# A change to a kernel

A Trainium2 kernel in raw Bass. Each change is traced through the code before it is run; then its result is given, and at the end why.

## The inputs

From the reference program:

~~~python
D_MODEL = 1024
BATCH = 1
SEQ = 256
DEPTH = 2
HEAD_DIM = 64
Q_BLOCK = 128
GLA_HEADS = 4
GLA_DK = 64
GLA_DV = 128
GLA_GATE_RANK = 16
GLA_GATE_TAU = 16.0
GLA_CHUNK = 64
DSA_HEADS = 8
IDX_HEADS = 8
IDX_DIM = 64
DSA_TOPK_MAX = 256
FOX_HEADS = 8
FORGET_BIAS_MEAN = 2.0
DIL_HEADS = 8
DIL_PATTERNS = ((128, 1), (512, 4), (2048, 16))
REL_BUCKETS = 32
REL_MAX_DIST = 2048
REL_HEADS = 8
D_FF = 2816
N_EXPERTS = 8
TOP_K = 2
D_FF_EXPERT = 3584
ALPHA = (2 * DEPTH) ** 0.25
BETA = (8 * DEPTH) ** -0.25
LN_EPS = 1e-5
AB_SPLITS = (GLA_HEADS * GLA_DK, GLA_HEADS * GLA_DK, GLA_HEADS * GLA_DV, GLA_HEADS * GLA_DV, GLA_GATE_RANK,
             DSA_HEADS * HEAD_DIM, DSA_HEADS * HEAD_DIM, DSA_HEADS * HEAD_DIM,
             IDX_HEADS * IDX_DIM, IDX_DIM, IDX_HEADS)
CD_SPLITS = (FOX_HEADS * HEAD_DIM, FOX_HEADS * HEAD_DIM, FOX_HEADS * HEAD_DIM, FOX_HEADS,
             DIL_HEADS * HEAD_DIM, DIL_HEADS * HEAD_DIM, DIL_HEADS * HEAD_DIM)
W_AB = sum(AB_SPLITS)
def setup_inputs(seed=0):
    out = dict(first_inputs(seed))
    for name, value in second_inputs(seed + 1).items():
        if name != "x":
            out[name + "_2"] = value
    return out
def setup_inputs(seed=0):
    import zlib
    import numpy as np
    out = dict(_drawn_inputs(seed))
    spreads = {}
    factors = {'b_gate_a': 4.054,
     'g_norm_a': 8.0,
     'b_forget': 33.664,
     'mix_norm_g_2': 5.167,
     'conv_b_2': 9.813,
     'conv_ln_g_2': 18.81,
     'conv_ln_b_2': 19.562,
     'ffn_norm_g_2': 3.972,
     'final_norm_g_2': 7.738}
    for name, (base, spread) in spreads.items():
        noise = np.random.default_rng([zlib.crc32(name.encode()), seed]).standard_normal(out[name].shape)
        drawn = base * np.exp(spread * noise) if base else spread * noise
        out[name] = jnp.asarray(drawn.astype(out[name].dtype))
    for name, factor in factors.items():
        out[name] = (out[name] * factor).astype(out[name].dtype)
    return out
~~~

## The kernel

This version passes the check below. Parts that the changes do not touch are left out, as marked.

~~~python
import concourse.bass as bass
from concourse import mybir
from contextlib import ExitStack
F32 = mybir.dt.float32
F32R = mybir.dt.float32r
I32 = mybir.dt.int32
U32 = mybir.dt.uint32
ALU = mybir.AluOpType
ACT = mybir.ActivationFunctionType
AX = mybir.AxisListType
P = 128
T = 256
TT = T // P
D = 1024
KT = D // P
H = 8
HD = 64
# ... lines 18 to 27 left out
REL = 384
CONV = 31
# ... lines 30 to 35 left out
NARROW = 168
# ... lines 37 to 45 left out
    return up_unit(c + 1) if c < NCH_M - 1 else L_BODY - 5
SILU_AT = [up_unit(c) + 1 + AHEAD for c in range(NCH_M)]
GATE_AT = [up_unit(c) + 3 + AHEAD for c in range(NCH_M)]
COPY_AT = [turn_unit(c) + AHEAD + (c < NCH_M - 1) for c in range(NCH_M)]
ADDED_AT = [5, 5, 6, 6]
# ... lines 51 to 62 stand in the diff
          mix_norm_g_2, w_in_2, rel_bias_2, conv_w_2, conv_b_2, conv_ln_g_2, conv_ln_b_2, w_out_2,
          ffn_norm_g_2, w_gate_2, w_up_2, w_down_2, final_norm_g_2,
          c_ident, c_cum, c_causal, c_iota, c_onehot, c_rowadd, c_rowsel, out):
    ctx = ExitStack()
    with ctx:
        def sb(name, shape, dt=F32):
            return ctx.enter_context(nc.sbuf_tensor(name, shape, dt))
        def sem(name):
            return ctx.enter_context(nc.semaphore(name))
# ... lines 72 to 76 left out
        xTh = sb("xTh", [P, KT, T], F32R)
        xTl = sb("xTl", [P, KT, T], F32R)
        wnh = sb("wnh", [P, KT * NARROW], F32R)
        wnl = sb("wnl", [P, KT * NARROW], F32R)
        lnw = sb("lnw", [P, 2, D])
        y = sb("y", [P, TT, D])
        ident = sb("ident", [P, P])
        cum = sb("cum", [P, TT, T])
        causal = sb("causal", [P, T])
# ... lines 86 to 88 left out
        bias = sb("bias", [P, H, T])
        bforget = sb("bforget", [8, 1])
        gnorm = sb("gnorm", [P, P])
        cw = sb("cw", [P, 4, 32])
        third_low_at = nc.sbuf_base
        tq = sb("tq", [P, 4, T])
        nr = sb("nr", [P, TT, 512])
        wl3 = nc.alloc_sbuf_tensor_at("wl3", [P, UW], F32R, offset=third_low_at)
        tk = sb("tk", [P, 4, T])
        nv = sb("nv", [P, TT, 512])
        ta = sb("ta", [P, 4, T])
        tb = sb("tb", [P, 4, T])
        nw = sb("nw", [P, TT, 512])
# ... lines 102 to 107 left out
        lg = sb("lg", [P, 2, 512])
        third_at = nc.sbuf_base
        pr = sb("pr", [P, 2, 512])
        pT = sb("pT", [P, 2, 512])
# ... lines 112 to 124 left out
        psum = ctx.enter_context(nc.psum_tensor("psum", [P, 8, 512], F32))
        bank = [psum[:, i, :] for i in range(8)]
        def pair_banks(i, n):
            return psum[:, 2 * (i % 2):2 * (i % 2) + 2, 0:n]
        rel_dram = nc.dram_tensor("rel_scratch", (3, P, H, REL), F32, kind="Internal").ap()
# ... lines 130 to 137 left out
        nvf = nv.rearrange("p t n -> p (t n)")
        gko = nvf[:, 0:768].rearrange("p (c t) -> p c t", c=2)
        wnraw = yf[:, 0:KT * NARROW]
        def early(w):
            return w[:, 0:KT * 152].rearrange("p (k n) -> p k n", k=KT)
# ... lines 143 to 148 stand in the diff
        convg = score.rearrange("p t n -> p (t n)")
        convb = gnat.rearrange("p t n -> p (t n)")
        mixg = lg.rearrange("p a n -> p (a n)")
        hs = tk[:, 0:2, :]
        hn = tk[:, 2:4, :]
        mTh, mTl = (w[:, 0:8 * P].rearrange("p (c f t) -> p c f t", c=2, f=4) for w in (wnh, wnl))
        mh = tk.rearrange("p c t -> p (c t)")[:, 0:FM]
# ... lines 156 to 160 left out
        negmax = small[:, 0:4]
        rsum = small[:, 8:40]
        rinv = small[:, 240:256]
# ... lines 164 to 177 left out
        lf = small[:, 192:208]
# ... lines 179 to 184 left out
        nfT = gnat[0:8, 0, :]
# ... lines 186 to 188 left out
        split_used = [sem("halves_used_0"), sem("halves_used_1")]
# ... lines 190 to 197 left out
        late_in = sem("late_constants")
        rel_out = sem("rel_rows_out")
        rel_in = [sem(f"rel_bias_in_{i}") for i in range(3)]
# ... lines 201 to 204 left out
        step_done = sem("step_done")
        step_evac = sem("step_copied")
# ... lines 207 to 211 left out
        ls_b = sem("log_sigmoid_ready")
# ... lines 213 to 220 left out
        a_scores = sem("scores_ready")
        a_max = sem("max_ready")
        a_exp = sem("probs_ready")
        a_tr = sem("probs_transposed")
# ... lines 225 to 231 stand in the diff
        x_ready = sem("norm_ready")
        sums_first = sem("sums_first_tile_ready")
        rs_ask = sem("variance_ready")
        rs_got = sem("rstd_ready")
# ... lines 236 to 267 left out
        conv_in = sem("conv_in_ready")
        conv_done = sem("conv_done")
# ... lines 270 to 273 left out
        v_chain = sem("vector_chain")
# ... lines 275 to 300 left out
            def at(self, s, n, more=0, rounds=0):
                self.s, self.n, self.more, self.rounds = s, n, more, rounds
        upad = gA[:, :, 0:CONV - 1 + T]
# ... lines 304 to 385 left out
        def _(pe):
            halves = Split()
            steps = [0]
            trs = [0]
            fresh = []
            sums = [0]
            freed = []
            def first_of(ins):
                if freed:
                    ins.then_inc(freed.pop(), 1)
            def split_unit(form):
                u_, loads, i, n = halves.place()
                pe.wait_ge(taken[halves.s][u_], loads)
                w_h, w_l = upper_half[i], lower_half[i]
                if form == "cols":
                    return (w_h.rearrange("p (k n) -> p k n", k=KT), w_l.rearrange("p (k n) -> p k n", k=KT))
                return (w_h.rearrange("p (k n) -> p k n", k=2), w_l.rearrange("p (k n) -> p k n", k=2))
            def split_done():
                freed.append(split_used[halves.s])
            def thirds(o, ws, xs, first, final, turned=False):
                a, b_ = (ws, xs) if not turned else (xs, ws)
                last = pe.matmul(o, a[0], b_[0], start=first, stop=False)
                first_of(last)
                pe.matmul(o, a[0], b_[1], start=False, stop=False)
                return pe.matmul(o, a[1], b_[0], start=False, stop=final)
            def step_bank():
                j = steps[0]
                steps[0] += 1
# ... lines 414 to 423 stand in the diff
                        last = thirds(ps[:, c * T:(c + 1) * T], (h_[:, k, n], l_[:, k, n]), (xTh[:, k, :], xTl[:, k, :]),
# ... lines 425 to 434 stand in the diff
                                      k == 0, k == KT - 1, turned=True)
                last.then_inc(step_done, 1)
                split_done()
            def narrow(part, c0, n):
                ps = step_bank()
                for k in range(KT):
# ... lines 441 to 443 left out
                last.then_inc(step_done, 1)
                pe.wait_ge(step_evac, steps[0])
                ps = step_bank()
                for t in range(TT):
                    last = pe.transpose(ps[:, t * n:(t + 1) * n], nt[0:n, t * P:(t + 1) * P], ident[0:n, 0:n])
                last.then_inc(step_done, 1)
            def transposes(src, n=None, ks=range(KT)):
                for t in range(TT):
                    if n == 0:
                        pe.wait_ge(x_in_sem[t], 16)
                    elif n is not None:
                        pe.wait_ge(x_ready if t else x_half, n)
                    for k in ks:
                        last = pe.transpose(bank[k // 2][:, (k % 2) * T + t * P:(k % 2) * T + (t + 1) * P],
                                            src[:, t, k * P:(k + 1) * P], ident[:, :])
                        first_of(last)
                        if t == 1 and k % 2 == 1:
                            last.then_inc(tr_done, 1)
                fresh.append((trs[0], ks))
                trs[0] += len(ks) // 2
            def need(k):
                if fresh and k % 2 == 0:
                    before, ks = fresh[0]
# ... lines 467 to 469 left out
            def attention(a, q, k, v, between=None, masked=False, forget=False):
                def scores(g):
                    i = g - 8 * a
                    t, hp, n = i // 4, i % 4, P * (i // 4 + 1)
                    if g >= 2:
                        pe.wait_ge(a_max, g - 1)
                    for hh in range(2):
                        rows = slice(HD * hh, HD * hh + HD)
# ... lines 478 to 488 left out
                def turn(g):
                    t = (g - 8 * a) // 4
                    pe.wait_ge(a_exp, g + 1)
                    if g >= 2:
                        pe.wait_ge(a_pT, g - 1)
# ... lines 494 to 499 left out
                    last.then_inc(a_tr, 1)
                def values(g):
                    i = g - 8 * a
                    t, hp = i // 4, i % 4
                    pe.wait_ge(a_pT, g + 1)
                    if hp == 0 and a > 0:
                        pe.wait_ge(a_done, 2 * (a - 1) + t + 1)
# ... lines 507 to 512 left out
                    last.then_inc(a_pv, 1)
                for g in range(8 * a, 8 * a + 10):
                    if g < 8 * a + 8:
                        scores(g)
                    if g == 8 * a + 1 and between is not None:
                        between()
                        pe.wait_ge(step_evac, steps[0])
                    if 8 * a < g <= 8 * a + 8:
# ... lines 521 to 526 stand in the diff
                    h_, l_ = split_unit("rows")
                    for kk, t in ([(kk, t) for kk in range(2) for t in range(TT)] if j < 3 else
                                  [(kk, t) for t in range(TT) for kk in range(2)]):
                        k = 2 * j + kk
                        if t == 0:
                            need(k)
                        m = slice(t * P, (t + 1) * P)
                        for n in range(2):
                            c = slice(n * 512, (n + 1) * 512)
                            last = thirds(bank[4 + 2 * t + n][:, :], (h_[:, kk, c], l_[:, kk, c]),
                                          (xTh[:, k, m], xTl[:, k, m]), k == 0, k == KT - 1, turned=True)
                        if k == KT - 1:
                            last.then_inc(sums_done if t else sums_first, 1)
                    split_done()
                sums[0] += 3 in js
            def up(s, ft, shift=0):
                for w in range(2):
                    h_, l_ = split_unit("cols")
                    for f in range(2):
                        ps = bank[(ft + f) % 4]
# ... lines 547 to 556 left out
            def down(s, c, first, final, shift=0):
                h_, l_ = split_unit("rows")
# ... lines 559 to 612 left out
            for i in range(8):
# ... lines 614 to 618 left out
                for hh in range(2):
                    rows = slice(HD * hh, HD * hh + HD)
# ... lines 621 to 626 left out
            ps = step_bank()
# ... lines 628 to 655 left out
            pe.wait_ge(step_evac, 14)
# ... lines 657 to 664 left out
            def values_projected():
# ... lines 666 to 670 left out
            pe.wait_ge(step_evac, steps[0])
            pe.wait_ge(mask_ready, 1)
            attention(0, tq, tk, nv, values_projected_0, masked=True)
            pe.wait_ge(a_done, 2)
            transposes(u)
            out_projection()
            transposes(x, 1)
# ... lines 678 to 703 stand in the diff
            pe.wait_ge(route_ready, 1)
            ps = step_bank()
            pe.matmul(ps[:, 0:8], cum[:, 0, 0:P], chosen[:, 0:8], start=True, stop=True)
            pe.matmul(ps[:, 8:16], cum[:, 0, P:T], chosen[:, 0:8], start=True, stop=False)
            pe.matmul(ps[:, 8:16], cum[:, 1, P:T], chosen[:, 8:16], start=False, stop=True)
            pe.matmul(ps[0:1, 16:24], ones[:, 0:1], chosen[:, 0:8], start=True, stop=False)
            pe.matmul(ps[0:1, 16:24], ones[:, 0:1], chosen[:, 8:16], start=False, stop=True).then_inc(step_done, 1)
# ... lines 711 to 726 left out
            pe.wait_ge(step_evac, steps[0])
# ... lines 728 to 735 left out
            def expert_up(c, w, j, e):
                if c >= 1 and j == 0:
                    pe.wait_ge(m_gate if w else m_silu, e * NCH_M + c)
                h_, l_ = unit("wide")
# ... lines 740 to 757 left out
            def expert_down(c, e):
                for j in range(2):
                    h_, l_ = unit("rows")
# ... lines 761 to 810 left out
            pe.wait_ge(late_in, 80)
            for i in range(4):
                if i == 0:
                    ps = step_bank()
                last = pe.transpose(ps[:, i * 32:(i + 1) * 32], convw[:, i * P:(i + 1) * P], ident[0:32, 0:32])
            last.then_inc(step_done, 1)
            halves.at(0, LENGTHS[0], trips * L_BODY, trips * (L_BODY // UNITS))
            for _ in range(AHEAD):
                proj_transposed()
            halves.at(1, 0)
            for _ in range(5):
# ... lines 822 to 828 stand in the diff
                    last = pe.transpose(ps[:, c * P:(c + 1) * P], ta[:, c, t * P:(t + 1) * P], ident[:, :])
                last.then_inc(step_done, 1)
            pe.wait_ge(a_done, 8)
            transposes(u, ks=range(4))
            out_projection(range(2))
            pe.wait_ge(conv_out, 2)
            transposes(u, ks=range(4, KT))
# ... lines 836 to 839 left out
        def _(act):
            steps = [0]
            trs = [0]
            chain = [0]
            def link(ins):
                chain[0] += 1
                ins.then_inc(a_chain, 1)
                act.wait_ge(a_chain, chain[0])
            def load(dst, src):
                act.dma_start(dst, src).then_inc(consts_in, 16)
            halves = Split()
            def upper(after=None, count=0):
                u_, loads, i, n = halves.place()
                s_ = halves.s
                act.wait_ge(landed[s_][u_], loads * 16)
                if after is not None:
                    act.wait_ge(after, count)
                elif not isinstance(n, int) or n >= 2:
                    act.wait_ge(split_used[s_], n - 1)
                act.activation(upper_half[i], ring[:, u_, :], ACT.Copy).then_inc(hi_ready[s_], 1)
            def copy_transposed(gs=range(4)):
                for g in gs:
                    trs[0] += 1
                    act.wait_ge(tr_done, trs[0])
                    act.activation(xTh[:, 2 * g:2 * g + 2, :], bank[g].rearrange("p (k t) -> p k t", k=2),
                                   ACT.Copy).then_inc(tr_evac, 1)
# ... lines 866 to 870 left out
            def copy_step(dst, func=ACT.Copy, scale=1.0):
                act.activation(dst, step_out().rearrange("p (k t) -> p k t", k=2), func,
                               scale=scale).then_inc(step_evac, 1)
            def log_sigmoid_parts(ps, z, a):
# ... lines 875 to 878 left out
                act.activation(a, a, ACT.Ln, bias=1.0).then_inc(ls_a, 1)
            def attention(a, between=None):
                def exps(g):
                    t, hp, n = (g - 8 * a) // 4, (g - 8 * a) % 4, P * ((g - 8 * a) // 4 + 1)
                    act.wait_ge(a_max, g + 1)
                    if g >= 2:
                        act.wait_ge(a_tr, g - 1)
                    for hh in range(2):
                        col = (a % 2) * 16 + t * 8 + 2 * hp + hh
                        last = act.activation(pr[:, g % 2, hh * T:hh * T + n], lg[:, g % 2, hh * T:hh * T + n],
                                              ACT.Exp, bias=negmax[:, 2 * (g % 2) + hh:2 * (g % 2) + hh + 1],
                                              accum_out=rsum[:, col:col + 1])
                    last.then_inc(a_exp, 1)
                def copy(g):
                    t = (g - 8 * a) // 4
                    act.wait_ge(a_tr, g + 1)
                    if g >= 2:
                        act.wait_ge(a_pv, g - 1)
                    dst = pT[:, g % 2, :].rearrange("p (h s t) -> p h s t", h=2, s=2)[:, :, 0:t + 1, :]
                    src = bank[6 + g % 2].rearrange("p (h s t) -> p h s t", h=2, s=2)[:, :, 0:t + 1, :]
                    act.activation(dst, src, ACT.Copy).then_inc(a_pT, 1)
                if a >= 2:
                    act.wait_ge(a_done, 2 * (a - 1))
                for g in range(8 * a, 8 * a + 9):
                    if g < 8 * a + 8:
                        exps(g)
                    if g == 8 * a + 1 and between is not None:
# ... lines 906 to 911 stand in the diff
                ft = 2 * c
                for f in range(2):
                    act.wait_ge(up_done[s], ft + f + 1 + shift)
                    if ft + f >= 2:
                        act.wait_ge(gated[s], ft + f - 1 + shift)
                    act.activation(hs[:, f, :], bank[(ft + f) % 4][:, 0:T], ACT.Silu).then_inc(silu_done[s], 1)
                upper()
                for f in range(2):
# ... lines 920 to 922 left out
                    act.activation(hTh[:, c % 2, f, :], hn[:, f, :], ACT.Copy).then_inc(h_high[s], 1)
# ... lines 924 to 980 left out
            for c in range(2):
# ... lines 982 to 984 left out
                for j in range(4):
# ... lines 986 to 989 left out
                    if j > 0:
# ... lines 991 to 993 left out
                        last = act.activation(gko[:, c, o:o + 64 * j], gT[:, c, 0:64 * j], ACT.Exp,
                                              bias=gT[:, c, b_:b_ + 1], scale=-1.0)
# ... lines 996 to 1006 left out
            def copies(*dsts):
                for dst in dsts:
                    copy_step(dst)
                    upper()
# ... lines 1011 to 1013 left out
            upper()
            upper()
            upper()
            upper(sums_done, 1)
            copy_transposed()
            ffn(0)
            copy_transposed()
# ... lines 1021 to 1039 stand in the diff
            copy_transposed()
            act.activation(nt[0:8, :], step_out()[0:8, 0:T], ACT.Copy).then_inc(step_evac, 1)
            act.activation(rl, step_out()[:, 0:16], ACT.Copy).then_inc(step_evac, 1)
            act.wait_ge(gate_ask, 1)
            act.activation(e2[:, 2:4], e2[:, 0:2], ACT.Exp).then_inc(gate_got, 1)
            ps = step_out()
            link(act.activation(slot, ps[:, 0:16], ACT.Copy))
            act.activation(counts[0:1, :], ps[0:1, 16:24], ACT.Copy).then_inc(step_evac, 1)
            def gathered(n):
                for i in range(2):
                    act.wait_ge(xe_done, n * 2 + (i - 1))
                    act.activation(xTh[:, 4 * i:4 * i + 4, 0:P], bank[6 + i].rearrange("p (k t) -> p k t", k=4),
                                   ACT.Copy).then_inc(xe_ready, 1)
            def turned(n):
                act.wait_ge(pt_done, n)
                act.activation(dispT[:, :], bank[6][:, 0:T], ACT.Copy)
                act.activation(slotg[:, :], bank[7][:, 0:1], ACT.Copy).then_inc(pt_ready, 1)
# ... lines 1057 to 1130 left out
        def _(dve):
            chain = [0]
            norms = [0]
            def link(ins):
                chain[0] += 1
                ins.then_inc(v_chain, 1)
                dve.wait_ge(v_chain, chain[0])
# ... lines 1138 to 1145 left out
            def lower():
                u_, _, i, n = halves.place()
                s_ = halves.s
                dve.wait_ge(hi_ready[s_], n + 1)
                dve.tensor_tensor(lower_half[i], ring[:, u_, :], upper_half[i].bitcast(F32), ALU.subtract)\
                   .then_inc(taken[s_][u_], 1)
            trs = [0]
            def lower_transposed(gs=range(4)):
                for g in gs:
                    trs[0] += 1
                    dve.wait_ge(tr_evac, trs[0])
                    k = slice(2 * g, 2 * g + 2)
                    dve.tensor_tensor(xTl[:, k, :], bank[g].rearrange("p (k t) -> p k t", k=2),
                                      xTh[:, k, :].bitcast(F32), ALU.subtract).then_inc(tr_low, 1)
# ... lines 1160 to 1206 left out
            def rms_norm(dst, n_sq, signals, *sums):
# ... lines 1208 to 1219 left out
                for t in range(TT):
                    dve.wait_ge(rs_got, asked[t])
                    dve.scalar_tensor_tensor(dst[:, t, :], x[:, t, :], rstd[:, t:t + 1], w,
                                             ALU.mult, ALU.mult).then_inc(signals[t], 1)
            def pairs(ap, n):
                return ap.rearrange("p (h s) -> p h s", h=2)[:, :, 0:n]
            def attention(a, add, v_off, between=None, taps=0):
                for g in range(8 * a, 8 * a + 8):
                    if g == 8 * a + 2 and between is not None:
                        between()
                    t, hp, n = (g - 8 * a) // 4, (g - 8 * a) % 4, P * ((g - 8 * a) // 4 + 1)
                    dve.wait_ge(a_scores, g + 1)
                    if g >= 2:
                        dve.wait_ge(a_exp, g - 1)
                    link(dve.tensor_tensor(pairs(lg[:, g % 2, :], n), pair_banks(g, n),
                                           add(hp, T - n), ALU.add))
                    dve.tensor_reduce(negmax[:, 2 * (g % 2):2 * (g % 2) + 2], pairs(lg[:, g % 2, :], n),
                                      AX.X, ALU.max, negate=True).then_inc(a_max, 1)
                    for _ in range(taps):
                        next_tap()
                for t in range(TT):
                    dve.wait_ge(a_pv, 8 * a + 4 * (t + 1))
                    r0 = (a % 2) * 16 + t * 8
                    link(dve.reciprocal(rinv[:, t * 8:t * 8 + 8], rsum[:, r0:r0 + 8]))
                    dve.tensor_tensor(u[:, t, v_off:v_off + 512].rearrange("p (h d) -> p h d", h=8),
# ... lines 1245 to 1250 stand in the diff
                for _ in range(before):
                    lower()
                ft = 2 * c
                for f in range(2):
# ... lines 1255 to 1288 left out
            for i in range(8):
                t, hp, n = i // 4, i % 4, P * (i // 4 + 1)
# ... lines 1291 to 1354 left out
            def two_units():
                lower()
                lower()
            two_units()
            dve.wait_ge(rel_in[0], 16)
# ... lines 1360 to 1363 left out
            layer_norm(y, sums_done, 1)
            lower_transposed()
            lower()
            ffn(0)
            layer_norm(y, down_done[0], NCH_D)
            lower_transposed()
# ... lines 1370 to 1382 stand in the diff
            lower()
            dve.wait_ge(step_evac, STEPS_ROUTER)
            tiles = [slice(8 * t, 8 * t + 8) for t in range(TT)]
            def both(step):
                for t, s8 in enumerate(tiles):
# ... lines 1388 to 1391 left out
            dve.tensor_tensor(e2[:, 0:2], best[:, 1:16:8], best[:, 0:16:8], ALU.subtract).then_inc(gate_ask, 1)
# ... lines 1393 to 1395 left out
            dve.tensor_tensor(chosen, oh1, oh2, ALU.add).then_inc(route_ready, 1)
# ... lines 1397 to 1407 left out
            dve.wait_ge(step_evac, STEPS_ROUTER + 1)
# ... lines 1409 to 1451 left out
            def expert_out(n):
                dve.tensor_scalar(y[:, 0, 512:1024], bank[5][:, :], slotg[:, 0:1], None, ALU.mult).then_inc(ye_ready, 1)
            assert halves.n == LENGTHS[0] + AHEAD
            with dve.Fori(0, trips) as e:
# ... lines 1456 to 1458 left out
                for p in range(AHEAD, L_BODY + AHEAD):
# ... lines 1460 to 1472 left out
                    lower()
            dve.wait_ge(unit_used, trips * L_BODY + 1)
            expert_out(trips)
            for i in range(4):
                scatter_add(trips, i)
            halves.at(1, 0)
# ... lines 1479 to 1495 stand in the diff
                        last = dve.scalar_tensor_tensor(ta[:, c, :], upad[:, c, j:j + T], cw[:, c, j:j + 1], ta[:, c, :],
                                                        ALU.mult, ALU.add)
                link(last)
            while taps[0] < CONV - 16:
# ... lines 1500 to 1502 left out
            dve.wait_ge(rel_in[2], 16)
            attention(3, relative(), 0, two_units, taps=2)
            assert taps[0] == CONV
            dve.nop().then_inc(conv_done, 1)
            lower_transposed(range(2))
            dve.wait_ge(step_evac, STEPS_CONV)
            dve.wait_ge(late_in, 80)
            moments(lambda t: nr[:, t, :], range(TT), 512)
            for t in range(TT):
                link(dve.scalar_tensor_tensor(nr[:, t, :], nr[:, t, :], mv[:, 2 * t:2 * t + 1], convg,
                                              ALU.subtract, ALU.mult))
                dve.scalar_tensor_tensor(nr[:, t, :], nr[:, t, :], rstd[:, t:t + 1], convb,
                                         ALU.mult, ALU.add).then_inc(conv_n, 1)
# ... lines 1516 to 1525 left out
        def _(pool):
# ... lines 1527 to 1531 left out
            def bias_table(i):
                src = bass.AP(rel_dram.tensor, i * P * H * REL + P - 1, [[H * REL - 1, P], [REL, H], [1, T]])
# ... lines 1534 to 1544 left out
            def lower(s_, n):
                halves.at(s_, n)
                u_, _, i, n = halves.place()
                pool.wait_ge(hi_ready[s_], n + 1)
                pool.tensor_tensor(lower_half[i], ring[:, u_, :], upper_half[i].bitcast(F32), ALU.subtract)\
                    .then_inc(taken[s_][u_], 1)
            def link(ins):
                chain[0] += 1
                ins.then_inc(g_chain, 1)
                pool.wait_ge(g_chain, chain[0])
# ... lines 1555 to 1557 left out
            for i in range(3):
                pool.wait_ge(step_evac, 7 + i)
                pool.dma_start(rel_dram[i].rearrange("t h j -> h t j"),
                               relrow[:, i, :].unsqueeze(1).broadcast_to([H, P, REL])).then_inc(rel_out, 16)
# ... lines 1562 to 1565 left out
            pool.wait_ge(a_done, 2)
# ... lines 1567 to 1570 left out
            pool.dma_start(rowsel[:, :, :], c_rowsel).then_inc(late_in, 16)
# ... lines 1572 to 1574 left out
            pool.wait_ge(a_done, 6)
            bias_table(2)
            pool.wait_ge(late_in, 16)
            pool.dma_start(convw[0:31, :], conv_w_2[0]).then_inc(late_in, 16)
            pool.dma_start(convw[31:32, :], conv_b_2).then_inc(late_in, 16)
            pool.dma_start(convg[:, :], conv_ln_g_2.broadcast_to([P, 512])).then_inc(late_in, 16)
            pool.dma_start(convb[:, :], conv_ln_b_2.broadcast_to([P, 512])).then_inc(late_in, 16)
            lower(0, LENGTHS[0])
            rstd_tiles()
            weights(3, (ln_g[1, 1:2, :], ln_b[1, 1:2, :]))
            pool.dma_start(mixg, mix_norm_g_2.broadcast_to([P, D])).then_inc(ln_in, 16)
# ... lines 1586 to 1604 stand in the diff
            weights(6, (final_norm_g_2.rearrange("(a d) -> a d", a=1),))
            rstd_tiles()
def constants():
    import numpy as np
    t = np.arange(T)
    cum = (t[:, None] <= t[None, :]).astype(np.float32).reshape(TT, P, T).transpose(1, 0, 2)
# ... lines 1611 to 1621 left out
    rowsel = np.zeros((8, 8, P), np.float32)
    for h in range(8):
        rowsel[h, h] = 1
# ... lines 1625 to 1651 left out
~~~

## The check

Each version is built for the chip and then run in the instruction-level simulator with its race detector on. The run must end, and the outputs must be finite and agree with the reference within bounds. A version can fail by a data race, a semaphore race, a deadlock, NaN or inf, wrong values, a read of memory that it has not written, or a refusal by the build. The simulator fills memory that was never written with NaN and refuses most reads of bytes that still belong to an earlier tile. The race detector takes semaphore waits and drains, with what follows from them, as order. Queue order serves between TensorE's matmuls and transposes, except in the row-tile case below; on another engine it does not order a compute instruction's write after an earlier compute instruction's read, whatever the distance. It also counts as data races, when nothing orders them, two engines on one PSUM bank and 32-partition quadrant, reads included; two matmuls from different row tiles of one tiling mode into one bank and quadrant; and two Pool instructions in which different Q7 cores both read or both write the same 16 partitions, the cores being counted from each operand's start partition. A wait on an engine's compute instruction covers its earlier compute instructions. Most reads of SBUF or PSUM bytes last written under another tensor's name are refused, padding included.

## Change 1, to the kernel above

~~~diff
--- before.py
+++ after.py
@@ -51,12 +51,22 @@
 TURNED_AT = 9
 DISPATCH_AT = 16
 GATHERED_AT = up_unit(NCH_M - 1) + 4 + AHEAD
+CD_SCORES = [0, 1, 2, 3, 4, 5, 6, 7, 10, 11, 12, 13, 16, 17, 18, 19]
+CD_TURNED = [2, 3, 4, 5, 6, 7, 8, 9, 12, 13, 14, 15, 17, 18, 19, 20]
+CD_VALUES = [3, 4, 5, 6, 7, 8, 9, 10, 13, 14, 15, 16, 18, 19, 20, 21]
+CD_OUT_TURNED = [8, 14, 20, 22]
+CD_FIRST = 8
+def at(places, gap):
+    return [s for s, p in enumerate(places) if p == gap]
+def step_of(g):
+    t = g // 2 % 2
+    return g // 4, t, 2 * (g // 4 % 2) + g % 2, P * (t + 1)
 AB = dict(qa=0, ka=256, va=512, ra=1024, ga=1536, qb=1552, kb=2064, vb=2576, qi=3088, ki=3600, wi=3664)
 CD = dict(qc=0, kc=512, vc=1024, fc=1536, qd=1544, kd=2056, vd=2568)
 B2 = dict(q=0, k=512, v=1024, a=1536, g=2048)
 AB_ORDER = [AB["qi"], AB["qi"] + 256, AB["qa"], AB["ka"], AB["va"], AB["va"] + 256, AB["ra"], AB["ra"] + 256,
             AB["qb"], AB["qb"] + 256, AB["kb"], AB["kb"] + 256, AB["vb"], AB["vb"] + 256]
-CD_ORDER = [CD[n] + 256 * i for n in ("qc", "kc", "vc", "qd", "kd", "vd") for i in range(2)]
+CD_ORDER = [CD[n + h] + 256 * i for h in "cd" for i in range(2) for n in "qkv"]
 B2_ORDER = [B2[n] + 256 * i for n in ("a", "g", "q", "k", "v") for i in range(2)]
 def build(nc, x_in, ln_g, ln_b, rel_table, w_in_ab, w_gate_a, b_gate_a, g_norm_a, w_out_ab, w_in_cd,
           b_forget, w_out_cd, w1_dense, w3_dense, w2_dense, w_router, w1_moe, w3_moe, w2_moe,
@@ -143,6 +153,7 @@
         def later(w):
             return w[:, KT * 152:KT * NARROW].rearrange("p (k n) -> p k n", k=KT)
         hTh, hTl = (w[:, 0:4 * T].rearrange("p (c f t) -> p c f t", c=2, f=2) for w in (wnh, wnl))
+        uTh, uTl = (w[:, 0:4 * T].rearrange("p (k t) -> p k t", k=4) for w in (wnh, wnl))
         gaf = gA.rearrange("p h n -> p (h n)")
         rowsel = gaf[0:8, 0:8 * P].rearrange("p (h t) -> p h t", h=8)
         convw = gT.rearrange("p c t -> p (c t)")[0:32, :]
@@ -225,7 +236,9 @@
         a_pT = sem("probs_copied")
         a_pv = sem("probs_used")
         a_done = sem("heads_normed")
-        mix_done = sem("mixer_out_ready")
+        o_turned = sem("mixer_out_transposed")
+        o_high = sem("mixer_out_upper")
+        o_low = sem("mixer_out_lower")
         sums_done = sem("sums_ready")
         sums_evac = sem("sums_copied")
         x_half = sem("norm_first_tile_ready")
@@ -414,10 +427,12 @@
                 if j >= 2:
                     pe.wait_ge(step_evac, j - 1)
                 return bank[6 + j % 2]
-            def proj_transposed():
+            def proj_transposed(middle=None):
                 ps = step_bank()
                 h_, l_ = split_unit("cols")
                 for c in range(2):
+                    if c == 1 and middle is not None:
+                        middle()
                     n = slice(c * P, (c + 1) * P)
                     for k in range(KT):
                         need(k)
@@ -425,10 +440,12 @@
                                       k == 0, k == KT - 1)
                 last.then_inc(step_done, 1)
                 split_done()
-            def proj_natural():
+            def proj_natural(middle=None):
                 ps = step_bank()
                 h_, l_ = split_unit("cols")
                 for t in range(TT):
+                    if t == 1 and middle is not None:
+                        middle()
                     m = slice(t * P, (t + 1) * P)
                     for k in range(KT):
                         last = thirds(ps[:, t * 256:(t + 1) * 256], (h_[:, k, :], l_[:, k, :]), (xTh[:, k, m], xTl[:, k, m]),
@@ -521,6 +538,71 @@
                         turn(g - 1)
                     if g >= 8 * a + 2:
                         values(g - 2)
+            projected = {}
+            def group_scores(g, q, k, forget=False):
+                G, t, hp, n = step_of(g)
+                if g % 4 == 0:
+                    pe.wait_ge(step_evac, projected["k", G])
+                pe.wait_ge(a_max, g)
+                for hh in range(2):
+                    rows = slice(HD * hh, HD * hh + HD)
+                    o = bank[hh][:, 0:n]
+                    last = pe.matmul(o, q[rows, hp, t * P:(t + 1) * P], k[rows, hp, 0:n], start=True, stop=not forget)
+                    first_of(last)
+                    if forget:
+                        last = pe.matmul(o, rowsel[:, 2 * hp + hh, :], nfT[:, 0:n], start=False, stop=True)
+                last.then_inc(a_scores, 1)
+            def group_turn(g, to, before):
+                G, t, hp, n = step_of(g)
+                pe.wait_ge(a_exp, g + 1)
+                pe.wait_ge(a_pT, before)
+                for hh in range(2):
+                    for s in range(t + 1):
+                        last = pe.transpose(to[:, (2 * hh + s) * P:(2 * hh + s + 1) * P],
+                                            pr[:, g % 2, hh * T + s * P:hh * T + (s + 1) * P], ident[:, :])
+                        first_of(last)
+                last.then_inc(a_tr, 1)
+            def group_values(g, v, to):
+                G, t, hp, n = step_of(g)
+                pe.wait_ge(a_pT, g + 1)
+                if g % 4 == 0:
+                    pe.wait_ge(step_evac, projected["v", G])
+                    pe.wait_ge(a_done, G - 1)
+                for hh in range(2):
+                    h = 2 * hp + hh
+                    o = t * 256 + (2 * (g % 2) + hh) * HD
+                    for s in range(t + 1):
+                        last = pe.matmul(to[:, o:o + HD], pT[:, g % 2, (2 * hh + s) * P:(2 * hh + s + 1) * P],
+                                         v[:, s, h * HD:(h + 1) * HD], start=(s == 0), stop=(s == t))
+                        first_of(last)
+                last.then_inc(a_pv, 1)
+            def turn_out(j, to, groups, scored):
+                pe.wait_ge(a_done, groups)
+                pe.wait_ge(a_max, scored)
+                for kk in range(2):
+                    for t in range(TT):
+                        last = pe.transpose(to[:, kk * T + t * P:kk * T + (t + 1) * P],
+                                            u[:, t, (2 * j + kk) * P:(2 * j + kk + 1) * P], ident[:, :])
+                        first_of(last)
+                last.then_inc(o_turned, 1)
+            def out_unit(j, turned, middle=None):
+                h_, l_ = split_unit("rows")
+                pe.wait_ge(o_low, turned)
+                for i, (kk, t) in enumerate([(kk, t) for kk in range(2) for t in range(TT)] if j < 3 else
+                                            [(kk, t) for t in range(TT) for kk in range(2)]):
+                    if i == 2 and middle is not None:
+                        middle()
+                    k = 2 * j + kk
+                    m = slice(t * P, (t + 1) * P)
+                    xs = (uTh[:, k, m], uTl[:, k, m]) if k < 4 else (xTh[:, k, m], xTl[:, k, m])
+                    for n in range(2):
+                        c = slice(n * 512, (n + 1) * 512)
+                        last = thirds(bank[4 + 2 * t + n][:, :], (h_[:, kk, c], l_[:, kk, c]), xs,
+                                      k == 0, k == KT - 1, turned=True)
+                    if k == KT - 1:
+                        last.then_inc(sums_done if t else sums_first, 1)
+                split_done()
+                sums[0] += j == 3
             def out_projection(js=range(4)):
                 pe.wait_ge(step_evac, steps[0])
                 for j in js:
@@ -678,26 +760,49 @@
             ffn(0)
             transposes(x, 2)
             narrow(later, 0, 8)
-            for _ in range(4):
-                proj_transposed()
-            for _ in range(2):
-                proj_natural()
-            pe.wait_ge(ls_b, 2)
-            ps = step_bank()
-            for t in range(TT):
-                last = pe.matmul(ps[0:8, 0:T], lf[:, t * 8:(t + 1) * 8], cum[:, t, :], start=(t == 0), stop=(t == 1))
-                if t == 0:
-                    first_of(last)
-            last.then_inc(step_done, 1)
-            for _ in range(4):
-                proj_transposed()
+            def cd_gap(i):
+                for s in at(CD_SCORES, i):
+                    if s == 8:
+                        pe.wait_ge(o_low, 1)
+                    if s == 12:
+                        pe.wait_ge(o_low, 2)
+                    if s < 8:
+                        group_scores(CD_FIRST + s, tq, tk, forget=True)
+                    else:
+                        group_scores(CD_FIRST + s, ta, tb)
+                for s in at(CD_TURNED, i):
+                    g = CD_FIRST + s
+                    group_turn(g, bank[2] if s >= 12 else bank[2 + s % 2], g if s >= 13 else g - 1)
+                for s in at(CD_VALUES, i):
+                    group_values(CD_FIRST + s, nv if s < 8 else nw, bank[(4, 5, 4, 3)[s // 4]])
+                for j in at(CD_OUT_TURNED, i):
+                    turn_out(j, bank[(1, 0, 0, 1)[j]], 2 + j + 1, CD_FIRST + (8, 12, 16, 16)[j])
+            for w in range(12):
+                middle = (lambda: cd_gap(2 * w - 6)) if w >= 3 else None
+                if w % 3 < 2:
+                    proj_transposed(middle)
+                else:
+                    proj_natural(middle)
+                if w % 3 > 0:
+                    projected["kv"[w % 3 - 1], CD_FIRST // 4 + w // 3] = steps[0]
+                if w >= 3:
+                    cd_gap(2 * w - 5)
+                if w == 2:
+                    pe.wait_ge(ls_b, 2)
+                    ps = step_bank()
+                    for t in range(TT):
+                        last = pe.matmul(ps[0:8, 0:T], lf[:, t * 8:(t + 1) * 8], cum[:, t, :], start=(t == 0), stop=(t == 1))
+                        if t == 0:
+                            first_of(last)
+                    last.then_inc(step_done, 1)
+                    pe.wait_ge(step_evac, steps[0])
+                    pe.wait_ge(late_in, 16)
             pe.wait_ge(step_evac, steps[0])
-            pe.wait_ge(late_in, 16)
-            attention(1, tq, tk, nv, values_projected, forget=True)
-            attention(2, ta, tb, nw)
-            pe.wait_ge(a_done, 6)
-            transposes(u)
-            out_projection()
+            pe.wait_ge(a_done, 5)
+            for j in range(4):
+                out_unit(j, j + 1, (lambda: cd_gap(18 + 2 * j)) if j < 3 else None)
+                if j < 3:
+                    cd_gap(19 + 2 * j)
             transposes(x, 3)
             pe.wait_ge(sums_evac, sums[0])
             narrow(later, 8, 8)
@@ -822,7 +927,7 @@
                 proj_transposed()
             pe.wait_ge(step_evac, steps[0])
             attention(3, tq, tk, nv, values_projected)
-            pe.wait_ge(conv_done, 2)
+            pe.wait_ge(conv_done, 1)
             for t in range(TT):
                 ps = step_bank()
                 for c in range(4):
@@ -906,6 +1011,27 @@
                         between()
                     if g > 8 * a:
                         copy(g - 1)
+            def group_exps(g):
+                G, t, hp, n = step_of(g)
+                act.wait_ge(a_max, g + 1)
+                act.wait_ge(a_tr, g - 1)
+                for hh in range(2):
+                    col = G % 4 * 8 + t * 4 + 2 * (g % 2) + hh
+                    last = act.activation(pr[:, g % 2, hh * T:hh * T + n], lg[:, g % 2, hh * T:hh * T + n],
+                                          ACT.Exp, bias=negmax[:, 2 * (g % 2) + hh:2 * (g % 2) + hh + 1],
+                                          accum_out=rsum[:, col:col + 1])
+                last.then_inc(a_exp, 1)
+            def group_copy(g, of):
+                t = step_of(g)[1]
+                act.wait_ge(a_tr, g + 1)
+                act.wait_ge(a_pv, g - 1)
+                dst = pT[:, g % 2, :].rearrange("p (h s t) -> p h s t", h=2, s=2)[:, :, 0:t + 1, :]
+                src = of.rearrange("p (h s t) -> p h s t", h=2, s=2)[:, :, 0:t + 1, :]
+                act.activation(dst, src, ACT.Copy).then_inc(a_pT, 1)
+            def out_upper(j, of, turned):
+                act.wait_ge(o_turned, turned)
+                dst = uTh[:, 2 * j:2 * j + 2, :] if j < 2 else xTh[:, 2 * j:2 * j + 2, :]
+                act.activation(dst, of.rearrange("p (k t) -> p k t", k=2), ACT.Copy).then_inc(o_high, 1)
             def silus(s, c, before, shift=0):
                 for _ in range(before):
                     upper()
@@ -1021,19 +1147,34 @@
             act.wait_ge(consts_in, CONSTS)
             act.activation(nt[0:8, :], step_out()[0:8, 0:T], ACT.Identity, bias=bforget[:, 0:1]).then_inc(step_evac, 1)
             log_sigmoid_parts(step_out()[:, 0:16], flz, fla)
-            for q, k, v in ((tq, tk, nv), (ta, tb, nw)):
-                for i in range(2):
+            def cd_gap(i):
+                for s in at(CD_TURNED, i):
+                    group_copy(CD_FIRST + s, bank[2] if s >= 12 else bank[2 + s % 2])
+                for s in at(CD_SCORES, i):
+                    group_exps(CD_FIRST + s)
+                for j in at(CD_OUT_TURNED, i):
+                    out_upper(j, bank[(1, 0, 0, 1)[j]], j + 1)
+            for w in range(12):
+                q, k, v = ((tq, tk, nv), (ta, tb, nw))[w // 6]
+                i = w // 3 % 2
+                if w >= 3:
+                    cd_gap(2 * w - 6)
+                if w % 3 == 0:
                     copy_step(q[:, 2 * i:2 * i + 2, :], scale=HD ** -0.5)
-                    upper()
-                copies(k[:, 0:2, :], k[:, 2:4, :])
-                if q is tq:
-                    copies(v[:, :, 0:256], v[:, :, 256:512])
+                elif w % 3 == 1:
+                    copy_step(k[:, 2 * i:2 * i + 2, :])
+                else:
+                    copy_step(v[:, :, 256 * i:256 * i + 256])
+                upper()
+                if w == 2:
                     act.activation(nfT, step_out()[0:8, 0:T], ACT.Copy, scale=-1.0).then_inc(step_evac, 1)
-            attention(1, lambda: copies(nw[:, :, 0:256], nw[:, :, 256:512]))
-            attention(2)
-            copy_transposed()
-            upper()
-            upper()
+                if w >= 3:
+                    cd_gap(2 * w - 5)
+            for j in range(2):
+                cd_gap(18 + 2 * j)
+                upper()
+                cd_gap(19 + 2 * j)
+            cd_gap(22)
             upper()
             upper(a_done, 6)
             upper(sums_done, 2)
@@ -1245,6 +1386,27 @@
                                       bank[4 + t].rearrange("p (h d) -> p h d", h=8),
                                       rinv[:, t * 8:t * 8 + 8].unsqueeze(2).broadcast_to([P, 8, HD]),
                                       ALU.mult).then_inc(a_done, 1)
+            def group_add(g, add):
+                G, t, hp, n = step_of(g)
+                dve.wait_ge(a_scores, g + 1)
+                dve.wait_ge(a_exp, g - 1)
+                link(dve.tensor_tensor(pairs(lg[:, g % 2, :], n), psum[:, 0:2, 0:n], add(hp, T - n), ALU.add))
+                dve.tensor_reduce(negmax[:, 2 * (g % 2):2 * (g % 2) + 2], pairs(lg[:, g % 2, :], n),
+                                  AX.X, ALU.max, negate=True).then_inc(a_max, 1)
+            def group_normed(G, c0, of):
+                dve.wait_ge(a_pv, 4 * G + 4)
+                r = rinv[:, G % 2 * 8:G % 2 * 8 + 8]
+                link(dve.reciprocal(r, rsum[:, G % 4 * 8:G % 4 * 8 + 8]))
+                dve.tensor_tensor(u[:, :, c0:c0 + 256].rearrange("p t (h d) -> p t h d", h=4),
+                                  of.rearrange("p (t h d) -> p t h d", t=2, h=4),
+                                  r.rearrange("p (t h) -> p t h", t=2).unsqueeze(3).broadcast_to([P, TT, 4, HD]),
+                                  ALU.mult).then_inc(a_done, 1)
+            def out_lower(j, of, turned):
+                dve.wait_ge(o_high, turned)
+                k = slice(2 * j, 2 * j + 2)
+                high, low = (uTh, uTl) if j < 2 else (xTh, xTl)
+                dve.tensor_tensor(low[:, k, :], of.rearrange("p (k t) -> p k t", k=2),
+                                  high[:, k, :].bitcast(F32), ALU.subtract).then_inc(o_low, 1)
             def relative():
                 return lambda hp, lo: bias[:, 2 * hp:2 * hp + 2, lo:T]
             def gates(s, c, before, shift=0):
@@ -1370,13 +1532,28 @@
             for _ in range(3):
                 lower()
             log_sigmoid(flz, fla, lf, 2)
-            for _ in range(8):
+            def causally(hp, lo):
+                return causal[:, lo:T].unsqueeze(1).broadcast_to([P, 2, T - lo])
+            def cd_gap(i):
+                for s in at(CD_SCORES, i):
+                    if s == 8:
+                        dve.wait_ge(rel_in[1], 16)
+                    group_add(CD_FIRST + s, causally if s < 8 else relative())
+                for s in at(CD_VALUES, i):
+                    if s % 4 == 3:
+                        group_normed(CD_FIRST // 4 + s // 4, 256 * (s // 4), bank[(4, 5, 4, 3)[s // 4]])
+                for j in at(CD_OUT_TURNED, i):
+                    out_lower(j, bank[(1, 0, 0, 1)[j]], j + 1)
+            lower()
+            for w in range(3, 12):
+                cd_gap(2 * w - 6)
+                cd_gap(2 * w - 5)
                 lower()
-            attention(1, lambda hp, lo: causal[:, lo:T].unsqueeze(1).broadcast_to([P, 2, T - lo]), 0, two_units)
-            dve.wait_ge(rel_in[1], 16)
-            attention(2, relative(), 512)
-            lower_transposed()
-            two_units()
+            for j in range(2):
+                cd_gap(18 + 2 * j)
+                cd_gap(19 + 2 * j)
+                lower()
+            cd_gap(22)
             halves.skip()
             layer_norm(y, sums_done, 2)
             lower_transposed()
@@ -1479,17 +1656,17 @@
             dve.wait_ge(sc_added, trips * 4 + 4)
             layer_norm(u)
             rms_norm(u, 0, (x_half, x_ready))
-            dve.memset(upad[:, 0:3, 0:CONV - 1], 0.0)
+            dve.memset(upad[:, 0:4, 0:CONV - 1], 0.0)
             lower_transposed()
             for _ in range(2):
                 lower()
             dve.wait_ge(conv_in, 1)
-            link(dve.tensor_tensor(upad[:, 0:3, CONV - 1:], ta[:, 0:3, :], tb[:, 0:3, :], ALU.mult))
+            link(dve.tensor_tensor(upad[:, 0:4, CONV - 1:], ta[:, 0:4, :], tb[:, 0:4, :], ALU.mult))
             taps = [0]
             def next_tap():
                 j = taps[0]
                 taps[0] += 1
-                for c in range(3):
+                for c in range(4):
                     if j == 0:
                         last = dve.tensor_scalar(ta[:, c, :], upad[:, c, 0:T], cw[:, c, 0:1], cw[:, c, 31:32], ALU.mult, ALU.add)
                     else:
@@ -1586,19 +1763,6 @@
             rstd_tiles()
             rstd_tiles()
             weights(5, (ffn_norm_g_2,))
-            product = nw[:, 0, 0:T]
-            pool.memset(upad[:, 3, 0:CONV - 1], 0.0)
-            pool.wait_ge(conv_in, 1)
-            link(pool.tensor_tensor(upad[:, 3, CONV - 1:], ta[:, 3, :], tb[:, 3, :], ALU.mult))
-            for j in range(CONV):
-                factor = cw[:, 3, j:j + 1].broadcast_to([P, T])
-                if j == 0:
-                    link(pool.tensor_tensor(ta[:, 3, :], upad[:, 3, 0:T], factor, ALU.mult))
-                    link(pool.tensor_tensor(ta[:, 3, :], ta[:, 3, :], cw[:, 3, 31:32].broadcast_to([P, T]), ALU.add))
-                else:
-                    link(pool.tensor_tensor(product, upad[:, 3, j:j + T], factor, ALU.mult))
-                    link(pool.tensor_tensor(ta[:, 3, :], ta[:, 3, :], product, ALU.add))
-            pool.nop().then_inc(conv_done, 1)
             rstd_of(2)
             lower(1, 11)
             rstd_tiles()
~~~

### Trace

1. Hunks in order.
- Tables CD_SCORES, CD_TURNED, CD_VALUES and CD_OUT_TURNED, `at`, `step_of`; CD_ORDER becomes q0,k0,v0,q1,k1,v1 per mixer.
- `uTh`/`uTl` are views of `wnh`/`wnl`, elements 0..1023.
- `mix_done` goes; `o_turned`, `o_high`, `o_low` come.
- PE: `middle` hooks; `group_scores` (banks 0,1), `group_turn` (2,3), `group_values` (4,5,4,3), `turn_out` (1,0,0,1), `out_unit` (4..7); a new CD loop; `conv_done` wait 2→1.
- ACT: `group_exps`, `group_copy`, `out_upper`, and the reordered copies.
- DVE: `group_add`, `group_normed`, `out_lower`, the new loop; conv on 4 channels.
- Pool: its conv block and `nop` are removed.

2. Numbering. g runs 8..23, G is 2..5. For g=8, t=0, hp=0; g=10, t=1, hp=0; g=12, G=3, hp=2; g=23, G=5, t=1, hp=3. Four groups add 4 to `a_done`, which was 2, giving 6. Pool's `a_done, 6` and the a=3 wait of 4 keep reachable counts.

3. Are q, k, v present? `projected` gets k at w=1,4,7,10 and v at w=2,5,8,11. Scores s=4 sit in gap 4 (w=5 middle) and need k of w=4. s=12 sits in gap 16 (w=11 middle) and needs k of w=10. Values s=12 sit in gap 18, v of w=11. ACT's w=3 copy writes `tq[:, 2:4]` while group 2 reads hp 0,1, so the slices are disjoint. The DMA order q,k,v matches the w%3 branches.

4. Banks 0,1. `pe.wait_ge(a_max, g)` means the DVE reduce of g-1 is done, which follows its linked PSUM read. `turn_out(0)` at gap 8 writes bank 1 after `a_max` 16, i.e. s=7. Score s=8 at gap 10 waits `o_low` 1. j=1 takes bank 0 after `a_max` 20; s=12 waits `o_low` 2. j=2,3 wait for 24. Nothing is left open on these two banks.

5. Banks 2,3. For s=2..11 the wait `a_pT ≥ g-1` covers the copy of g-2, the same bank. Group 5 values enter bank 3 at s=12 only after `a_pT ≥ g+1`, which includes s=11's copy out of bank 3. Could ACT still read bank 3? Not after that count.

6. Banks 4..7. G=4 reuses bank 4 after `a_done ≥ 3`, i.e. G=2 normed. Output units start after `step_evac` of all steps and `a_done ≥ 5`, so banks 4 to 7 are free. Score, transpose and value matmuls inside an open output group start other banks; the Trainium skill's PSUM page limits a `first_mm` clear to its own bank and quadrants. Score halves at rows 0 and 64 go to different banks. The forget matmul shares the bank: K=8 after K=64, so it is another tiling mode, not two row tiles of one mode.

7. Slots. `group_exps` waits `a_tr ≥ g-1` for `pr`, `group_copy` waits `a_pv ≥ g-1` for `pT`, `group_add` waits `a_exp ≥ g-1` for `lg` and `negmax`. `rsum` columns for G=2,3,4,5 start at 16,24,0,8; a=3 writes 16..31 after `a_done ≥ 4`. The column formula t*4+2*(g%2)+hh equals the PSUM layout t*256+head*64 and the broadcast. `rinv` is linked before use, and intervening linked adds cover the earlier read before G+2 rewrites it.

8. Can the gaps deadlock? Gap 2: PE scores s=2 needs the add of s=1; then turn s=0 needs exp of gap 0. ACT copies s=0 first, then exps s=2, needing `a_tr` for s=0. Gap 10: the add of s=8 needs scores that wait `o_low` 1, made in gap 8. Gaps 17..21: turns s=12..15 at 17,18,19,20; copy s=14 at 19 needs values s=12 at 18. Gap 22: `a_done` 6 comes at gap 21.

9. Weight halves. ACT has 12+2+1 plain uppers, as before; DVE has 3+1+9+2=15 lowers and the skip, as before. The old tail (o2, o3, next unit, then `sums_done`) fits ACT leading by two units and DVE lowering from unit 1, Pool taking unit LENGTHS[0]=16. Question: at w=2 ACT's upper of unit 4 waits for unit 2's release, which fires on the log matmul behind `ls_b`. DVE's three lowers are then units 1..3, whose uppers end at w=1, so `log_sigmoid` is reached first; unit 4 is the separate `lower()`. Later, unit w+2 waits for the first PE instruction of gap 2w-5, which needs only earlier gaps. At j=0,1 units 14 and 15 are released by gaps 19 and 21. Unit 16 is released in `out_unit(3)`, after `o_low` 4, and DVE has lowered 15 before that. The alignment before the loop lies partly in omitted `ffn` lines.

10. Output operands. `uTh` takes elements 0..1023 of `wnh`; the `later` part starts at 1216, so the router's narrow weights survive. ffn's `hTh` reads finished before the `x` chain. `xTh[:, 4:8]` is rewritten after `o_turned` 3, whose transposes follow the w=11 matmuls on PE. PE waits `o_low`, which follows `o_high`. All users dropped the same four `u` transposes, so `tr_*` counts agree; `sums[0]` grows once. The third half, reused at `a_done` 6, is free because all `pT` and `tq` reads precede.

11. Bias and constants. `rel_in[1]` is awaited before s=8. Pool's first printed wait is `a_done` 2; lines near it are omitted. Table 2 waits `a_done` 6, after all bias reads. `late_in` 16 and the `nfT` copy are awaited before w=3.

12. Convolution. DVE now pads, multiplies and taps all 4 channels; each tap ends in `link(last)`, covering the four writes, and `assert taps[0] == CONV` still counts taps. Pool's product and both its `conv_done` and writes to `ta[:, 3]` disappear, and PE waits 1. `cw[:, 3]` comes in the same tensor as the other channels.

13. Legality. `group_normed` uses three free dimensions, with PSUM in one input only. F32R outputs keep the existing view style. No SBUF allocation is added and three semaphores replace one.

14. Forecast: the riskiest access is the rewrite of score banks and half buffers amid projections. It is closed by `pe.wait_ge(a_max, g)`, the `o_low` waits and the release in each odd gap. No fault is found; the residual risk is omitted Pool and `ffn` lines.

Verdict before the run: it passes the check (chance of passing: 80 in 100).

### Result

The version passed the check. It also gave the right result on a Trainium2 chip.

## Why change 1 passed

A near version failed with a data race:

~~~text
PsumBankConflict: PSUM bank conflict (core 0): PE WRITE(psum) and the earlier DVE READ(psum) both use PSUM bank 0, partitions 0-31, and nothing orders them: the earlier instruction is DVE instruction #252 and engine PE is only synchronized with DVE instructions through #250.
Prior Instruction I-7514 : DVE TensorTensor wait:S[probs_ready]>=7 out=[dt.float32@lg_set:[[1024, 128], [256, 2], [1, 128]]] in=[dt.float32@psum_set:[[4096, 128], [512, 2], [1, 128]], dt.float32@causal_set+128:[[256, 128], [0, 2], [1, 128]]] op=AluOpType.add  update:S[vector_chain]++1
[cut]
~~~

From that version to this one:

~~~diff
--- before.py
+++ after.py
@@ -52,5 +52,5 @@
 DISPATCH_AT = 16
 GATHERED_AT = up_unit(NCH_M - 1) + 4 + AHEAD
-CD_SCORES = [0, 1, 2, 3, 4, 5, 6, 7, 10, 11, 12, 13, 16, 16, 17, 18]
+CD_SCORES = [0, 1, 2, 3, 4, 5, 6, 7, 10, 11, 12, 13, 16, 17, 18, 19]
 CD_TURNED = [2, 3, 4, 5, 6, 7, 8, 9, 12, 13, 14, 15, 17, 18, 19, 20]
 CD_VALUES = [3, 4, 5, 6, 7, 8, 9, 10, 13, 14, 15, 16, 18, 19, 20, 21]
@@ -544,9 +544,8 @@
                 if g % 4 == 0:
                     pe.wait_ge(step_evac, projected["k", G])
-                if g >= 2:
-                    pe.wait_ge(a_max, g - 1)
+                pe.wait_ge(a_max, g)
                 for hh in range(2):
                     rows = slice(HD * hh, HD * hh + HD)
-                    o = bank[hh][:, g % 2 * T:g % 2 * T + n]
+                    o = bank[hh][:, 0:n]
                     last = pe.matmul(o, q[rows, hp, t * P:(t + 1) * P], k[rows, hp, 0:n], start=True, stop=not forget)
                     first_of(last)
@@ -1392,5 +1391,5 @@
                 dve.wait_ge(a_scores, g + 1)
                 dve.wait_ge(a_exp, g - 1)
-                link(dve.tensor_tensor(pairs(lg[:, g % 2, :], n), psum[:, 0:2, g % 2 * T:g % 2 * T + n], add(hp, T - n), ALU.add))
+                link(dve.tensor_tensor(pairs(lg[:, g % 2, :], n), psum[:, 0:2, 0:n], add(hp, T - n), ALU.add))
                 dve.tensor_reduce(negmax[:, 2 * (g % 2):2 * (g % 2) + 2], pairs(lg[:, g % 2, :], n),
                                   AX.X, ALU.max, negate=True).then_inc(a_max, 1)
~~~

The likeliest place to break is the score banks: `group_scores` writes banks 0 and 1 for every step, while `group_add` reads both through `psum[:, 0:2, 0:n]`. PE must not start step g until the vector add of step g-1 has read them. `pe.wait_ge(a_max, g)` gives that: `a_max` reaches g only after the reduce of step g-1, which follows that step's linked add.

The near version put odd steps 256 columns further along the same banks and waited only for `pe.wait_ge(a_max, g - 1)`, the reduce of step g-2. Different columns do not help: the Trainium skill's PSUM page has a TensorE write and a VectorE read of one bank and quadrant collide even at disjoint columns, and the check counts it as a race.

In the message, `probs_ready>=7` matches `dve.wait_ge(a_exp, g - 1)` at g=8, whose add reads bank 0 with the `causal` slice starting at 128. The PE write is not printed; likely it is step 9, whose wait of 8 covers only step 7. Here its wait is 9, which covers step 8.

The reuse of banks 0 and 1 by `turn_out` is held by its `scored` counts of 16, 20 and 24, and by the `o_low` waits before steps 16 and 20.

The trace in hindsight. The forecast was right. Step 4 decided it: it ties `a_max` at g to the reduce of g-1, the exact wait the near version lacked. Step 11 is false in "Pool's first printed wait is `a_done` 2": in the body, `pool.wait_ge(step_evac, 7 + i)` stands before it. Step 9's "unit LENGTHS[0]=16" has no support, since `LENGTHS` is not printed; its alignment of halves also rested on left-out `ffn` lines, as step 11 did on left-out Pool lines. The pass settles those doubts for the simulator, and the separate chip run gave the right result. The counts of 15 uppers and 15 lowers, the `rsum` columns and the 1216 boundary recount correctly.

To carry over. When PE work is interleaved so that consecutive steps share a PSUM bank, check that the wait before each write covers the other engine's read of the immediately preceding step, even where the two use different columns.
